# A change to a kernel

A Trainium2 kernel in Tile for eight cores. Each change is traced through the code before it is run; then its result is given, and at the end why.

## The inputs

From the reference program:

~~~python
D_MODEL = 1024
BATCH = 1
SEQ = 512
DEPTH = 1
DEC_BATCH = 1
DEC_SEQ = 512
PAST_LEN = 128
RET_HEADS = 4
RET_DK = 128
RET_DV = 256
RET_CHUNK = 128
ATT_GROUPS = ((128, 1), (512, 4), (2048, 16))
ATT_HEADS_PER_GROUP = 8
ATT_HEADS = ATT_HEADS_PER_GROUP * len(ATT_GROUPS)
ATT_DH = 64
N_EXPERTS = 16
EC_CAPACITY_FACTOR = 2
EXPERT_HIDDEN = 2048
ROPE_THETA = 10000.0
EPS = 1e-6
N_BRANCHES = 2
RQ = RET_HEADS * RET_DK
RV = RET_HEADS * RET_DV
AQ = ATT_HEADS * ATT_DH
A_OUT = ATT_HEADS_PER_GROUP * ATT_DH
IN_COLS = 2 * RQ + 2 * RV + 3 * AQ + N_BRANCHES * D_MODEL
kernel_name = "hybrid_retention_dilated_attn_ec_moe_encoder"
_drawn_inputs = setup_float32
def setup_float32(seed: int = 0) -> dict:
    key = jax.random.key(0)
    ks = jax.random.split(key, 20)
    f32 = jnp.float32
    def nrm(k, shape, scale):
        return jax.random.normal(k, shape, f32) * scale
    base_decay = jnp.log(1.0 - 2.0 ** (-5.0 - jnp.arange(RET_HEADS, dtype=f32)))
    return {
        "x_prompt": nrm(ks[0], (BATCH, SEQ, D_MODEL), 1.0),
        "x_sample": nrm(ks[1], (DEC_BATCH, DEC_SEQ, D_MODEL), 1.0),
        "norm_mix": 1.0 + nrm(ks[2], (DEPTH, D_MODEL), 0.02),
        "w_in": nrm(ks[3], (DEPTH, D_MODEL, IN_COLS), D_MODEL ** -0.5),
        "ret_log_decay_fwd": base_decay[None] * jnp.exp(nrm(ks[4], (DEPTH, RET_HEADS), 0.1)),
        "ret_log_decay_bwd": base_decay[None] * jnp.exp(nrm(ks[5], (DEPTH, RET_HEADS), 0.1)),
        "ret_norm": 1.0 + nrm(ks[6], (DEPTH, RV), 0.02),
        "w_ret_out": nrm(ks[7], (DEPTH, RV, D_MODEL), RV ** -0.5),
        "w_att_out": nrm(ks[8], (DEPTH, A_OUT, D_MODEL), A_OUT ** -0.5),
        "w_out": nrm(ks[9], (DEPTH, D_MODEL, D_MODEL), D_MODEL ** -0.5),
        "norm_ffn": 1.0 + nrm(ks[10], (DEPTH, D_MODEL), 0.02),
        "w_router": nrm(ks[11], (DEPTH, D_MODEL, N_EXPERTS), D_MODEL ** -0.5),
        "w_exp_gate": nrm(ks[12], (DEPTH, N_EXPERTS, D_MODEL, EXPERT_HIDDEN), D_MODEL ** -0.5),
        "w_exp_up": nrm(ks[13], (DEPTH, N_EXPERTS, D_MODEL, EXPERT_HIDDEN), D_MODEL ** -0.5),
        "w_exp_down": nrm(ks[14], (DEPTH, N_EXPERTS, EXPERT_HIDDEN, D_MODEL), EXPERT_HIDDEN ** -0.5),
        "norm_final": 1.0 + nrm(ks[15], (D_MODEL,), 0.02),
    }
def setup_float32(seed=0):
    import zlib
    import numpy as np
    out = dict(_drawn_inputs(seed))
    spreads = {}
    factors = {'norm_mix': 3.18, 'ret_norm': 4.974, 'norm_ffn': 3.349, 'norm_final': 2.857}
    for name, (base, spread) in spreads.items():
        noise = np.random.default_rng([zlib.crc32(name.encode()), seed]).standard_normal(out[name].shape)
        drawn = base * np.exp(spread * noise) if base else spread * noise
        out[name] = __import__('jax').numpy.asarray(drawn.astype(out[name].dtype))
    for name, factor in factors.items():
        out[name] = (out[name] * factor).astype(out[name].dtype)
    return out
def setup_inputs():
    return {k: jnp.asarray(v).astype(jnp.bfloat16) for k, v in setup_float32(0).items()}
~~~

## The kernel

This version passes the check below. Parts that the changes do not touch are left out, as marked.

~~~python
import math
import numpy as np
import concourse.bass as bass
from concourse import mybir
E8 = ("core_a", "core_b", "hbm")
BF = mybir.dt.bfloat16
F16 = mybir.dt.float16
F32 = mybir.dt.float32
I32 = mybir.dt.int32
ACT = mybir.ActivationFunctionType
ALU = mybir.AluOpType
AX = mybir.AxisListType
GROUPS = [list(range(8))]
EPS = 1e-6
def input_shard_spec():
    return {
        "w_exp_gate": (None, E8, None, None),
        "w_exp_up": (None, E8, None, None),
        "w_exp_down": (None, E8, None, None),
    }
def _tables():
# ... lines 22 to 24 left out
    c["id16"] = np.eye(128, dtype=np.float16)
    import ml_dtypes
    bf = ml_dtypes.bfloat16
    c["idbf"] = np.eye(128).astype(bf)
    perm = np.zeros((128, 2, 128), np.float16)
    for m in range(128):
        perm[(m + 64) % 128, 0, m] = 1
        perm[(m // 64) * 64 + (m % 64 + 32) % 64, 1, m] = 1
    c["perm"] = perm
# ... lines 34 to 39 left out
    c["trig_r"] = np.stack([np.cos(ang_r), np.sin(ang_r) * sg_r], 1).astype(np.float16)
    c["trig_a"] = np.stack([np.cos(ang_a), np.sin(ang_a) * sg_a], 1).astype(np.float16)
    d = np.arange(896)[None, :] - 384 - p[:, None]
    c["delta"] = np.stack([np.maximum(d, 0), np.maximum(-d, 0)], 1).astype(np.float16)
# ... lines 44 to 50 left out
    c["maskmax"] = mm.astype(bf)
    m1 = np.abs(p[:, None] - pp[None, :]) <= 64
    m2 = (p[:, None] - pp[None, :]) % 4 == 0
    m0 = np.abs(np.arange(256)[None, :] - 64 - p[:, None]) <= 64
    c["mask01"] = np.where(np.concatenate([m1, m2, m0, m1, m2, m0[:, 64:]], 1), 0, -1e30).astype(bf)
    wneg = np.zeros((128, 128), np.float32)
    wneg[[0, 1, 64, 65]] = -1
    c["wneg"] = wneg.astype(bf)
    f = np.zeros((128, 64 + 64 + 128), np.float32)
    f[:, 0:64] = np.arange(64)[None, :]
    f[:, 64:128] = (p[:, None] % 64) == np.arange(64)[None, :]
    f[:, 128:256] = (p[:, None] // 64) == (pp[None, :] // 64)
    c["f32c"] = f
    idx = 511 - (64 * np.arange(8)[None, :, None] + (p % 64)[:, None, None] + np.zeros((1, 1, 2)))
    c["idx"] = idx.astype(np.int32)
    return c
def kernel(tc, ins, outs, dbg=None):
    nc = tc.nc
    pid = nc.partition_id()
    s_id = pid % 2
    hh = pid // 2
    tabs = {k: nc.inline_tensor(v, name="tab_" + k) for k, v in _tables().items()}
    dts = {"id16": F16, "idbf": BF, "perm": F16, "trig_r": F16, "trig_a": F16, "delta": F16, "maskmax": BF,
           "mask01": BF, "wneg": BF, "f32c": F32, "idx": I32}
    w_in = ins["w_in"][0]
    import contextlib
    es = contextlib.ExitStack()
    with es, tc.manual_schedule(engines={mybir.EngineType.SP}):
        const = es.enter_context(tc.tile_pool(name="const", bufs=1))
        psum = es.enter_context(tc.tile_pool(name="psum", bufs=1, space=bass.MemoryType.PSUM))
        keep = es.enter_context(tc.tile_pool(name="keep", bufs=1))
        w1p = es.enter_context(tc.tile_pool(name="w1p", bufs=1))
        def mm_tile(name, shape=(128, 512), dt=F32):
            return psum.tile(list(shape), dt, name=name, tag="mm", bufs=6)
        def acc_tile(name):
            return psum.tile([128, 512], F32, name=name, tag="acc", bufs=2)
        T = {}
        def load_tab(pool, k, eng):
            a = tabs[k]
            T[k] = pool.tile(list(a.shape), dts[k], name="t_" + k)
            src = a.ap() if hasattr(a, "ap") and callable(a.ap) else a[:]
            eng.dma_start(out=T[k][:], in_=a[:])
        mhalf = const.tile([128, 1], F32, name="mhalf")
        nc.gpsimd.memset(mhalf[:], -0.5)
        def rsqrt(t, eps):
            nc.gpsimd.tensor_scalar(out=t[:], in0=t[:], scalar1=eps, scalar2=None, op0=ALU.add)
            nc.gpsimd.tensor_tensor(out=t[:], in0=t[:], in1=mhalf[:], op=ALU.pow)
        trig = {}
        def exchange(name, out, in_, **kw):
            with tc.collective(replica_groups=GROUPS, shared_outs=[out], sems=1, stream=name) as cc:
                inc = cc.remote_dma_broadcast_einops(out, in_, remote_sem=cc.sems[0], **kw)
                trig[name] = cc.last_trigger
                cc.wait_inc(cc.sems[0], inc, acquire=[out])
        x1 = keep.tile([128, 1024], F32, name="x1")
        gain_f = keep.tile([128, 1024], BF, name="gain_f")
        prob = keep.tile([128, 16], F32, name="prob")
        left = es.enter_context(contextlib.ExitStack())
        ring = left.enter_context(tc.tile_pool(name="ring", bufs=6))
# ... lines 109 to 161 stand in the diff
        gain_2 = p2.tile([128, 1024], BF, name="gain_2")
# ... lines 163 to 178 stand in the diff
            junk = mixp.tile([128, 1024], BF, name="junk", bufs=2)
            ss = mixp.tile([128, 1], F32, name="ss", bufs=2)
            nc.scalar.activation(out=junk[:], in_=src, func=ACT.Square, scale=1.0 / 32, accum_out=ss[:])
            rsqrt(ss, EPS)
            xn = mixp.tile([128, 1024], F16, name="xn", bufs=2)
            nc.vector.tensor_scalar(out=xn[:], in0=src, scalar1=ss[:], scalar2=None, op0=ALU.mult)
            ps = mm_tile("pst", (128, 8, 128), F16)
            for k in range(8):
# ... lines 187 to 211 stand in the diff
            ps = mm_tile("ps_vg")
            for k in range(8):
                nc.tensor.matmul(ps[:], lhsT=hT[:, k, i * 128:(i + 1) * 128], rhs=uB[:, k, :], start=(k == 0), stop=(k == 7))
            nc.scalar.activation(out=rv[:, i, :], in_=ps[:, 0:256], func=ACT.Copy)
# ... lines 216 to 233 stand in the diff
            for kt in range(4):
                nc.tensor.matmul(ps[:], lhsT=sd[:, kt, i * 128:(i + 1) * 128], rhs=rv[:, kt, :], start=(kt == 0), stop=(kt == 3))
            junk = mixp.tile([128, 256], BF, name="junk2", bufs=2)
            ss = mixp.tile([128, 1], F32, name="ssr", bufs=2)
# ... lines 238 to 243 stand in the diff
            for i in range(4):
                nc.tensor.transpose(ps[:, i * 128:(i + 1) * 128], gated[:, i, c * 128:(c + 1) * 128], T["id16"][:])
# ... lines 246 to 256 stand in the diff
            for sl in range(2):
                r = slice(64 * sl, 64 * sl + 64)
                nc.tensor.matmul(pm[sl][0][:], lhsT=qT[0][r, a::4], rhs=kT[0][r, :], start=True, stop=True)
                for g in (1, 2):
                    nc.tensor.matmul(pm[sl][1][:, (g - 1) * 128:g * 128], lhsT=qT[g][r, a::4], rhs=kT[g][r, a::4], start=True, stop=True)
            for sl in range(2):
                for h in range(2):
                    n = 512 if h == 0 else 256
# ... lines 265 to 270 stand in the diff
        nc.vector.tensor_tensor(out=mf[:], in0=mcol[:, :, :, 0], in1=mcol[:, :, :, 1], op=ALU.max)
# ... lines 272 to 284 stand in the diff
                nc.tensor.matmul(ps[:], lhsT=hT[:, k, i * 128:(i + 1) * 128], rhs=uC[:, k, 0:128], start=(k == 0), stop=(k == 7))
            ps2 = mm_tile("ps_v12", (128, 256))
            for k in range(8):
                nc.tensor.matmul(ps2[:], lhsT=hT[:, k, i::4], rhs=uC[:, k, 128:384], start=(k == 0), stop=(k == 7))
            for sl in range(2):
# ... lines 290 to 298 stand in the diff
            sc = [mm_tile(f"sc{sl}") for sl in range(2)]
            for sl in range(2):
                r = slice(64 * sl, 64 * sl + 64)
                for g in (1, 2):
                    o = slice((g - 1) * 128, g * 128)
                    nc.tensor.matmul(sc[sl][:, o], lhsT=kT[g][r, i::4], rhs=qT[g][r, i::4], start=True, stop=False)
                    nc.tensor.matmul(sc[sl][:, o], lhsT=T["wneg"][r, :], rhs=mrow[r, i::4], start=False, stop=True)
                o = slice(256, 256 + n0)
                nc.tensor.matmul(sc[sl][:, o], lhsT=kT[0][r, 128 * i:128 * i + 128], rhs=qT[0][r, lo:hi], start=True, stop=False)
                nc.tensor.matmul(sc[sl][:, o], lhsT=T["wneg"][r, :], rhs=mrow[r, lo:hi], start=False, stop=True)
            for sl in range(2):
                pt = ptall[:, 2 * i + sl, :]
                n = 256 + n0
                mo = 512 if i == 0 else 0
                sx = mixp.tile([128, 512], F32, name="sx", bufs=2)
# ... lines 314 to 359 stand in the diff
            nc.vector.scalar_tensor_tensor(out=u0[:], in0=gate[:, h * 512:h * 512 + 512], scalar=1.0, in1=pa[:], op0=ALU.add, op1=ALU.mult)
            nc.vector.scalar_tensor_tensor(out=u1[:], in0=gate[:, 1024 + h * 512:1024 + h * 512 + 512], scalar=1.0, in1=pb[:], op0=ALU.add, op1=ALU.mult)
            nc.vector.tensor_tensor(out=mg[:], in0=u0[:], in1=u1[:], op=ALU.add)
            ps = mm_tile("ps_mgt", (128, 4, 128), F16)
            for k in range(4):
                nc.tensor.transpose(ps[:, k, :], mg[:, k * 128:(k + 1) * 128], T["id16"][:])
            nc.scalar.activation(out=mt[:, h * 4:h * 4 + 4, :], in_=ps[:], func=ACT.Copy)
        ssx = p2.tile([128, 2], F32, name="ssx")
        for h in range(2):
            hs = slice(h * 512, h * 512 + 512)
            ps = mm_tile("ps_o")
            for k in range(8):
                nc.tensor.matmul(ps[:], lhsT=mt[:, k, :], rhs=w_o[h][:, k, :], start=(k == 0), stop=(k == 7))
            nc.vector.scalar_tensor_tensor(out=x1[:, hs], in0=ps[:], scalar=0.5, in1=xown[:, hs], op0=ALU.mult, op1=ALU.add)
            junk = p2.tile([128, 512], BF, name="junk4")
            nc.scalar.activation(out=junk[:], in_=x1[:, hs], func=ACT.Square, scale=1.0 / 32, accum_out=ssx[:, h:h + 1])
        rs = p2.tile([128, 1], F32, name="rs2")
        nc.vector.tensor_tensor(out=rs[:], in0=ssx[:, 0:1], in1=ssx[:, 1:2], op=ALU.add)
# ... lines 378 to 384 stand in the diff
        h2T = p2.tile([128, 8, 128], F16, name="h2T")
        nc.scalar.activation(out=h2T[:], in_=ps[:], func=ACT.Copy)
        ps = mm_tile("ps_r", (128, 16))
        for k in range(8):
            nc.tensor.matmul(ps[:], lhsT=h2T[:, k, :], rhs=w_r[:, k, :], start=(k == 0), stop=(k == 7))
        nm = p2.tile([128, 1], F32, name="nm")
        nc.vector.tensor_reduce(out=nm[:], in_=ps[:], axis=AX.X, op=ALU.max, negate=True)
        sm = p2.tile([128, 1], F32, name="sm")
        nc.scalar.activation(out=prob[:], in_=ps[:], func=ACT.Exp, bias=nm[:], accum_out=sm[:])
        nc.vector.reciprocal(out=sm[:], in_=sm[:])
# ... lines 395 to 400 stand in the diff
        rp = es.enter_context(tc.tile_pool(name="rank", bufs=1, reuse_waits="tile"))
        wgB = rp.tile([128, 8, 2048], BF, name="wgB")
        wuB = rp.tile([128, 8, 2048], BF, name="wuB")
        for q in range(4):
            for t, nm in ((wgB, "w_exp_gate"), (wuB, "w_exp_up")):
                wquarter(t, ins[nm][0, 1], q)
        key = rp.tile([128, 8, 2], F32, name="key")
        nc.vector.tensor_scalar(out=ac[:], in0=ac[:], scalar1=1e-30, scalar2=None, op0=ALU.max)
# ... lines 409 to 435 stand in the diff
            for d in range(4):
                dt = hf * 4 + d
                for r in range(8):
                    for s in range(2):
                        row = slice(64 * s, 64 * s + 64)
                        nc.tensor.matmul(pg[s][:, d, :, :], lhsT=h2a[row, r, dt * 128:(dt + 1) * 128], rhs=S[row, r, :, :], start=(r == 0), stop=(r == 7))
            for s in range(2):
                for e in range(2):
                    o, i_ = xsT[:, e, hf * 4:hf * 4 + 4, s, :], pg[s][:, :, e, :]
                    if s == 0:
# ... lines 446 to 467 stand in the diff
                wg, wu, wd = wgA, wuA, wdA
            else:
                wg, wu = wgB, wuB
                wd = w1p.tile([128, 16, 1024], BF, name="wdB", tag="w1")
                wdown(wd, ins["w_exp_down"][0, 1])
            hid = rp.tile([128, 16, 128], F16, name="hid", tag="hid")
            for q in range(4):
                pgt = mm_tile("pgt", (128, 4, 128))
                pup = mm_tile("pup", (128, 4, 128))
                for w, ps in ((wg, pgt), (wu, pup)):
                    for j in range(4):
                        f = q * 4 + j
                        for k in range(8):
                            nc.tensor.matmul(ps[:, j, :], lhsT=w[:, k, f * 128:(f + 1) * 128], rhs=xsT[:, e, k, :, :], start=(k == 0), stop=(k == 7))
# ... lines 482 to 503 stand in the diff
            nc.vector.tensor_tensor(out=x1[:, hs], in0=x1[:, hs], in1=py[h][:], op=ALU.add)
            junk = rp.tile([128, 512], BF, name="junk7", tag="jk", bufs=2)
            nc.scalar.activation(out=junk[:], in_=x1[:, hs], func=ACT.Square, scale=1.0 / 32, accum_out=ssf[:, h:h + 1])
        rf = rp.tile([128, 1], F32, name="rf")
        nc.vector.tensor_tensor(out=rf[:], in0=ssf[:, 0:1], in1=ssf[:, 1:2], op=ALU.add)
        rsqrt(rf, EPS)
        fin = rp.tile([128, 1024], BF, name="fin", tag="S")
        nc.vector.scalar_tensor_tensor(out=fin[:], in0=x1[:], scalar=rf[:], in1=gain_f[:], op0=ALU.mult, op1=ALU.mult)
        fa = w2p.tile([128, 8, 1024], BF, name="fa", tag="big")
        exchange("fin", fa[:], fin[:], repeat="R p f -> S p R f")
        for s in range(2):
            nc.sync.dma_start(out=outs[s][0].rearrange("(r p) d -> p r d", p=64), in_=fa[64 * s:64 * s + 64, :, :])
~~~

## The check

Each version is built for the chip and then run in the instruction-level simulator with its race detector on. The run must end, and the outputs must be finite and agree with the reference within bounds. A version can fail by a data race, a semaphore race, a deadlock, NaN or inf, wrong values, a read of memory that it has not written, or a refusal by the build. The simulator fills memory that was never written with NaN and refuses most reads of bytes that still belong to an earlier tile. Tile gives a tile its slot at its first write; tiles of one tag take their slots in the order in which the code first writes them, while other ready work may be reordered; a deadlock over slots is found when the kernel is built. The race detector takes semaphore waits and drains, with what follows from them, as order. Queue order serves between TensorE's matmuls and transposes, except in the row-tile case below; on another engine it does not order a compute instruction's write after an earlier compute instruction's read, whatever the distance. It also counts as data races, when nothing orders them, two engines on one PSUM bank and 32-partition quadrant, reads included; two matmuls from different row tiles of one tiling mode into one bank and quadrant; and two Pool instructions in which different Q7 cores both read or both write the same 16 partitions, the cores being counted from each operand's start partition. A wait on an engine's compute instruction covers its earlier compute instructions. Most reads of SBUF or PSUM bytes last written under another tensor's name are refused, padding included.

## Change 1, to the kernel above

~~~diff
--- before.py
+++ after.py
@@ -109,53 +109,63 @@
         p2 = left.enter_context(tc.tile_pool(name="p2", bufs=1))
         right = es.enter_context(contextlib.ExitStack())
         mixp = right.enter_context(tc.tile_pool(name="mix", bufs=1, side="right"))
-        xin = mixp.tile([128, 4, 1024], BF, name="xin", tag="xin")
+        xin = mixp.tile([128, 2, 4, 1024], BF, name="xin", tag="xin")
         gmix = mixp.tile([128, 8], BF, name="gmix")
+        for lo, hi in ((0, 1), (1, 2), (2, 4)):
+            for w, nm in enumerate(("x_prompt", "x_sample")):
+                nc.sync.dma_start(out=xin[:, w, lo:hi, :], in_=ins[nm][0, lo * 128:hi * 128, :].rearrange("(i p) d -> p i d", p=128), cond=(s_id == w))
+        load_tab(const, "id16", nc.scalar)
         nc.scalar.dma_start(out=gmix[:], in_=ins["norm_mix"][0].rearrange("(k p) -> p k", p=128), allow_slow_non_contiguous=True)
-        load_tab(const, "id16", nc.scalar)
-        for nm, want in (("x_prompt", 0), ("x_sample", 1)):
-            for i in range(4):
-                nc.scalar.dma_start(out=xin[:, i, :], in_=ins[nm][0, i * 128:(i + 1) * 128, :], cond=(s_id == want))
-        load_tab(mixp, "perm", nc.scalar)
-        load_tab(mixp, "trig_r", nc.scalar)
         def unit(name):
             return ring.tile([128, 8, 512], BF, name=name, tag="wr", bufs=6)
-        def wload(name, offs, w):
-            t = unit(name)
+        def wload(t, offs, w, js=None):
             for j, off in enumerate(offs):
-                nc.sync.dma_start(out=t[:, :, j * w:j * w + w], in_=w_in[:, bass.ds(off, w)].rearrange("(k p) c -> p k c", p=128))
-            return t
-        def dload(name, src, n=512):
-            t = unit(name)
+                if js is None or j in js:
+                    nc.sync.dma_start(out=t[:, :, j * w:j * w + w], in_=w_in[:, bass.ds(off, w)].rearrange("(k p) c -> p k c", p=128))
+        def dload(t, src, n=512):
             o = t[:] if n == 512 else t[:].rearrange("p k c -> p (k c)").rearrange("p (k c) -> p k c", c=n)
             kk = o.shape[1] // 2
             sv = src.rearrange("(k p) c -> p k c", p=128)
             for j in range(2):
                 nc.sync.dma_start(out=o[:, j * kk:j * kk + kk, :], in_=sv[:, j * kk:j * kk + kk, :])
             return o
-        uB = wload("uB", [hh * 256 + 1024, hh * 256 + 2048], 256)
-        uA = wload("uA", [hh * 128, hh * 128 + 512, hh * 128 + 3072, hh * 128 + 4608], 128)
+        uB, uA, uD, uC = [unit(n) for n in ("uB", "uA", "uD", "uC")]
+        oA = [hh * 128, hh * 128 + 512, hh * 128 + 3072, hh * 128 + 4608]
+        wload(uB, [hh * 256 + 1024, hh * 256 + 2048], 256)
+        wload(uA, oA, 128, (0, 1))
+        load_tab(mixp, "perm", nc.sync)
+        load_tab(mixp, "trig_r", nc.sync)
+        lg = mixp.tile([128, 2], BF, name="lg")
+        nc.sync.dma_start(out=lg[:, 0:1], in_=ins["ret_log_decay_fwd"][:, bass.ds(hh, 1)].to_broadcast([128, 1]), allow_slow_non_contiguous=True)
+        nc.sync.dma_start(out=lg[:, 1:2], in_=ins["ret_log_decay_bwd"][0:1, bass.ds(hh, 1)].to_broadcast([128, 1]), allow_slow_non_contiguous=True)
+        load_tab(mixp, "delta", nc.sync)
+        wload(uA, oA, 128, (2, 3))
         load_tab(mixp, "trig_a", nc.sync)
-        uD = wload("uD", [hh * 128 + 3584, hh * 128 + 5120, hh * 128 + 4096, hh * 128 + 5632], 128)
-        uC = wload("uC", [hh * 128 + 6144 + 512 * g for g in range(3)], 128)
-        for k in ("maskmax", "idbf", "wneg", "mask01"):
-            load_tab(mixp, k, nc.sync)
+        wload(uD, [hh * 128 + 3584, hh * 128 + 5120, hh * 128 + 4096, hh * 128 + 5632], 128)
         xown = p2.tile([128, 1024], BF, name="xown")
         nc.sync.dma_start(out=xown[0:64, :], in_=ins["x_prompt"][0, bass.ds(pid * 64, 64), :])
         nc.sync.dma_start(out=xown[64:128, :], in_=ins["x_sample"][0, bass.ds(pid * 64, 64), :])
-        gateW = [dload(f"ug{c}", w_in[:, 7680 + c * 512:8192 + c * 512]) for c in range(2)]
+        gret = mixp.tile([128, 2], BF, name="gret")
+        nc.sync.dma_start(out=gret[:], in_=ins["ret_norm"][0, bass.ds(hh * 256, 256)].rearrange("(c p) -> p c", p=128), allow_slow_non_contiguous=True)
+        for k in ("maskmax", "idbf"):
+            load_tab(mixp, k, nc.sync)
+        gateW = [dload(unit(f"ug{c}"), w_in[:, 7680 + c * 512:8192 + c * 512]) for c in range(2)]
+        wload(uC, [hh * 128 + 6144 + 512 * g for g in range(3)], 128)
+        for k in ("wneg", "mask01"):
+            load_tab(mixp, k, nc.sync)
         def wquarter(t, src, q):
             sv = src[:, q * 512:(q + 1) * 512].rearrange("(k p) c -> p k c", p=128)
-            for j in range(2):
-                nc.sync.dma_start(out=t[:, 4 * j:4 * j + 4, q * 512:(q + 1) * 512], in_=sv[:, 4 * j:4 * j + 4, :])
-        def wquarters(t, src):
-            for q in range(4):
-                wquarter(t, src, q)
-        def wdown(t, src):
-            for q in range(8):
-                nc.sync.dma_start(out=t[:, 2 * q:2 * q + 2, :], in_=src[q * 256:(q + 1) * 256, :].rearrange("(k p) c -> p k c", p=128))
+            return [nc.sync.dma_start(out=t[:, 4 * j:4 * j + 4, q * 512:(q + 1) * 512], in_=sv[:, 4 * j:4 * j + 4, :]) for j in range(2)]
+        def wdown(t, src, qs=range(8)):
+            return [nc.sync.dma_start(out=t[:, 2 * q:2 * q + 2, :], in_=src[q * 256:(q + 1) * 256, :].rearrange("(k p) c -> p k c", p=128)) for q in qs]
+        def gated_by(dma, name):
+            tc.add_manual_dep(dma.ins, trig[name].ins.name, mybir.DependencyInfo(mybir.DependencyClass.Sync, mybir.DependencyReason.DATA), reason="load queues behind the exchange")
         wgA = w1p.tile([128, 8, 2048], BF, name="wgA", tag="w1")
-        wquarters(wgA, ins["w_exp_gate"][0, 0])
+        for q in range(2):
+            wquarter(wgA, ins["w_exp_gate"][0, 0], q)
+        gateW += [dload(unit(f"ug{c}"), w_in[:, 7680 + c * 512:8192 + c * 512]) for c in range(2, 4)]
+        for q in range(2, 4):
+            wquarter(wgA, ins["w_exp_gate"][0, 0], q)
         w_r = p2.tile([128, 8, 16], BF, name="w_r")
         nc.sync.dma_start(out=w_r[:], in_=ins["w_router"][0].rearrange("(k p) c -> p k c", p=128), allow_slow_non_contiguous=True)
         nc.sync.dma_start(out=gain_f[:], in_=ins["norm_final"][:].unsqueeze(0).to_broadcast([128, 1024]))
@@ -163,16 +173,10 @@
         nc.sync.dma_start(out=gain_2[:], in_=ins["norm_ffn"][0:1, :].to_broadcast([128, 1024]))
         load_tab(const, "f32c", nc.sync)
         load_tab(const, "idx", nc.sync)
-        gateW += [dload(f"ug{c}", w_in[:, 7680 + c * 512:8192 + c * 512]) for c in range(2, 4)]
-        w_ro = [dload(f"uro{h}", ins["w_ret_out"][0, :, h * 512:h * 512 + 512]) for h in range(2)]
-        w_ao = dload("uao", ins["w_att_out"][0], 1024)
-        w_o = [dload(f"uo{h}", ins["w_out"][0, :, h * 512:h * 512 + 512]) for h in range(2)]
-        load_tab(mixp, "delta", nc.scalar)
-        lg = mixp.tile([128, 2], BF, name="lg")
-        nc.scalar.dma_start(out=lg[:, 0:1], in_=ins["ret_log_decay_fwd"][:, bass.ds(hh, 1)].to_broadcast([128, 1]), allow_slow_non_contiguous=True)
-        nc.scalar.dma_start(out=lg[:, 1:2], in_=ins["ret_log_decay_bwd"][0:1, bass.ds(hh, 1)].to_broadcast([128, 1]), allow_slow_non_contiguous=True)
-        gret = mixp.tile([128, 2], BF, name="gret")
-        nc.scalar.dma_start(out=gret[:], in_=ins["ret_norm"][0, bass.ds(hh * 256, 256)].rearrange("(c p) -> p c", p=128), allow_slow_non_contiguous=True)
+        t_ro0, t_ao, t_ro1, t_o0, t_o1 = [unit(n) for n in ("uro0", "uao", "uro1", "uo0", "uo1")]
+        w_ro = [dload(t, ins["w_ret_out"][0, :, h * 512:h * 512 + 512]) for h, t in ((0, t_ro0), (1, t_ro1))]
+        w_ao = dload(t_ao, ins["w_att_out"][0], 1024)
+        w_o = [dload(t, ins["w_out"][0, :, h * 512:h * 512 + 512]) for h, t in ((0, t_o0), (1, t_o1))]
         hT = mixp.tile([128, 8, 512], F16, name="hT")
         hTo = p2.tile([128, 8, 128], F16, name="hTo")
         def norm_T(src, dst):
@@ -187,25 +191,36 @@
                 nc.tensor.transpose(ps[:, k, :], xn[:, k * 128:(k + 1) * 128], T["id16"][:])
             nc.vector.tensor_tensor(out=dst, in0=ps[:], in1=gmix[:].unsqueeze(2).to_broadcast([128, 8, 128]), op=ALU.mult)
         for i in range(4):
-            norm_T(xin[:, i, :], hT[:, :, i * 128:(i + 1) * 128])
-        def proj_T(w, name):
-            ps = mm_tile(name)
+            norm_T(xin[:, bass.ds(s_id, 1), i, :].rearrange("p a d -> p (a d)"), hT[:, :, i * 128:(i + 1) * 128])
+        rots = {}
+        def rot_a(w, scale, name):
+            ps = mm_tile("ps_" + name)
             for k in range(8):
                 nc.tensor.matmul(ps[:], lhsT=w[:, k, :], rhs=hT[:, k, :], start=(k == 0), stop=(k == 7))
-            return ps
-        def rotate(w, tab, pi, scale, name):
-            ps = proj_T(w, "ps_" + name)
-            xs = mixp.tile([128, 512], F16, name="rot_x", bufs=2)
+            xs = mixp.tile([128, 512], F16, name="rot_x", bufs=3)
             nc.scalar.activation(out=xs[:], in_=ps[:], func=ACT.Copy, scale=scale)
+            rots[name] = xs
+        def rot_b(tab, pi, name):
+            xs = rots[name]
             sw = mm_tile("sw_" + name)
             nc.tensor.matmul(sw[:], lhsT=T["perm"][:, pi, :], rhs=xs[:], start=True, stop=True)
             t1 = mixp.tile([128, 512], F16, name="rot_a", bufs=2)
-            nc.vector.tensor_tensor(out=t1[:], in0=xs[:], in1=tab[:, 0, :], op=ALU.mult)
+            nc.vector.tensor_tensor(out=t1[:], in0=xs[:], in1=T[tab][:, 0, :], op=ALU.mult)
             t2 = mixp.tile([128, 512], F16, name="rot_b", bufs=2)
-            nc.vector.tensor_tensor(out=t2[:], in0=sw[:], in1=tab[:, 1, :], op=ALU.mult)
+            nc.vector.tensor_tensor(out=t2[:], in0=sw[:], in1=T[tab][:, 1, :], op=ALU.mult)
             o = mixp.tile([128, 512], F16, name=name)
             nc.vector.tensor_tensor(out=o[:], in0=t1[:], in1=t2[:], op=ALU.add)
             return o
+        qT, kT = [None] * 3, [None] * 3
+        aw = ((uA, 256), (uD, 0), (uD, 256))
+        def qa(g):
+            rot_a(aw[g][0][:, :, aw[g][1]:aw[g][1] + 128], 0.125, f"aq{g}")
+        def ka(g):
+            rot_a(aw[g][0][:, :, aw[g][1] + 128:aw[g][1] + 256], 1.0, f"ak{g}")
+        def qb(g):
+            qT[g] = rot_b("trig_a", 1, f"aq{g}")
+        def kb(g):
+            kT[g] = rot_b("trig_a", 1, f"ak{g}")
         rv = mixp.tile([128, 4, 256], F16, name="rv")
         gg = mixp.tile([128, 4, 256], F16, name="gg")
         for i in range(4):
@@ -216,18 +231,25 @@
             th = mixp.tile([128, 256], F32, name="th", bufs=2)
             nc.scalar.activation(out=th[:], in_=ps[:, 256:512], func=ACT.Tanh, scale=0.5)
             nc.vector.scalar_tensor_tensor(out=gg[:, i, :], in0=th[:], scalar=1.0, in1=ps[:, 256:512], op0=ALU.add, op1=ALU.mult)
-        rq = rotate(uA[:, :, 0:128], T["trig_r"], 0, 1.0, "rq")
-        rk = rotate(uA[:, :, 128:256], T["trig_r"], 0, 128 ** -0.5, "rk")
+        rot_a(uA[:, :, 0:128], 1.0, "rq")
+        rot_a(uA[:, :, 128:256], 128 ** -0.5, "rk")
         dz = mixp.tile([128, 896], F32, name="dz")
         dec = mixp.tile([128, 896], F16, name="dec")
         nc.vector.tensor_scalar(out=dz[:], in0=T["delta"][:, 0, :], scalar1=lg[:, 0:1], scalar2=None, op0=ALU.mult)
         nc.vector.scalar_tensor_tensor(out=dz[:], in0=T["delta"][:, 1, :], scalar=lg[:, 1:2], in1=dz[:], op0=ALU.mult, op1=ALU.add)
         nc.scalar.activation(out=dec[:], in_=dz[:], func=ACT.Exp)
+        rq = rot_b("trig_r", 0, "rq")
+        qa(0)
+        rk = rot_b("trig_r", 0, "rk")
+        ka(0)
+        qb(0)
         sd = mixp.tile([128, 4, 512], F16, name="sd")
         for kt in range(4):
             ps = mm_tile("ps_rs")
             nc.tensor.matmul(ps[:], lhsT=rk[:, kt * 128:(kt + 1) * 128], rhs=rq[:], start=True, stop=True)
             nc.vector.tensor_tensor(out=sd[:, kt, :], in0=ps[:], in1=dec[:, 384 - 128 * kt:896 - 128 * kt], op=ALU.mult)
+        qa(1)
+        kb(0)
         gated = mixp.tile([128, 4, 256], F16, name="gated")
         for i in range(4):
             ps = mm_tile("ps_ro", (128, 256))
@@ -238,6 +260,9 @@
             nc.scalar.activation(out=junk[:], in_=ps[:], func=ACT.Square, scale=2.0 / 16, accum_out=ss[:])
             rsqrt(ss, 4 * EPS)
             nc.vector.scalar_tensor_tensor(out=gated[:, i, :], in0=ps[:], scalar=ss[:], in1=gg[:, i, :], op0=ALU.mult, op1=ALU.mult)
+        norm_T(xown[:], hTo[:])
+        ka(1)
+        qb(1)
         rsend = mixp.tile([128, 2, 512], F16, name="rsend")
         for c in range(2):
             ps = mm_tile("ps_gt", (128, 512), F16)
@@ -246,11 +271,18 @@
             nc.vector.tensor_scalar(out=rsend[:, c, :], in0=ps[:], scalar1=gret[:, c:c + 1], scalar2=None, op0=ALU.mult)
         rrecv = p2.tile([128, 2, 8, 64], F16, name="rrecv")
         exchange("ret", rrecv[:], rsend[:].rearrange("p c (s t) -> p c s t", s=8), rearrange="R p c S t -> S p c R t")
-        norm_T(xown[:], hTo[:])
-        qT, kT = [], []
-        for g, (u, o) in enumerate(((uA, 256), (uD, 0), (uD, 256))):
-            qT.append(rotate(u[:, :, o:o + 128], T["trig_a"], 1, 0.125, f"aq{g}"))
-            kT.append(rotate(u[:, :, o + 128:o + 256], T["trig_a"], 1, 1.0, f"ak{g}"))
+        qa(2)
+        kb(1)
+        ka(2)
+        qb(2)
+        gate = p2.tile([128, 2048], F16, name="gate")
+        def gate_chunk(c):
+            ps = mm_tile("ps_g")
+            for k in range(8):
+                nc.tensor.matmul(ps[:], lhsT=hTo[:, k, :], rhs=gateW[c][:, k, :], start=(k == 0), stop=(k == 7))
+            nc.scalar.activation(out=gate[:, c * 512:(c + 1) * 512], in_=ps[:], func=ACT.Tanh, scale=0.5)
+        gate_chunk(0)
+        kb(2)
         mcol = mixp.tile([128, 4, 2, 2], F32, name="mcol")
         for a in range(4):
             pm = [[mm_tile(f"pm{sl}{h}", (128, 512 if h == 0 else 256)) for h in range(2)] for sl in range(2)]
@@ -265,6 +297,8 @@
                     junk = mixp.tile([128, 512], BF, name="junk3", bufs=2)
                     nc.vector.tensor_tensor_reduce(out=junk[:, 0:n], in0=pm[sl][h][:], in1=T["maskmax"][:, a, h * 512:h * 512 + n], scale=1.0,
                                                    scalar=-3e38, op0=ALU.add, op1=ALU.max, accum_out=mcol[:, a, sl, h:h + 1])
+            if a < 3:
+                gate_chunk(a + 1)
         min_ = mixp.tile([128, 4, 128], BF, name="min_")
         nc.gpsimd.memset(min_[:], 0.0)
         mf = mixp.tile([128, 4, 2], F32, name="mf")
@@ -272,13 +306,9 @@
         mview = min_[:].rearrange("p a (s c) -> p a s c", s=2)
         nc.vector.tensor_copy(out=mview[:, :, :, 0], in_=mf[:])
         nc.vector.tensor_tensor(out=mview[:, :, :, 1], in0=mf[:], in1=mview[:, :, :, 0], op=ALU.subtract)
-        mrow = mixp.tile([128, 512], BF, name="mrow")
-        ps = mm_tile("ps_mt", (128, 512), BF)
-        for a in range(4):
-            nc.tensor.transpose(ps[:, a * 128:(a + 1) * 128], min_[:, a, :], T["idbf"][:])
-        nc.vector.tensor_copy(out=mrow[:].rearrange("q (p a) -> q a p", a=4), in_=ps[:].rearrange("q (a p) -> q a p", a=4))
         va = mixp.tile([128, 4, 3, 2, 128], F16, name="va")
         nc.gpsimd.memset(va[:], 1.0)
+        mrow = mixp.tile([128, 512], BF, name="mrow")
         for i in range(4):
             ps = mm_tile("ps_v0", (128, 128))
             for k in range(8):
@@ -290,9 +320,22 @@
                 o = 64 * sl
                 nc.scalar.activation(out=va[:, i, 0, sl, o:o + 64], in_=ps[:, o:o + 64], func=ACT.Copy)
                 nc.scalar.activation(out=va[:, i, 1:3, sl, o:o + 64], in_=ps2[:].rearrange("p (g c) -> p g c", g=2)[:, :, o:o + 64], func=ACT.Copy)
+            if i == 2:
+                ps = mm_tile("ps_mt", (128, 512), BF)
+                for a in range(4):
+                    nc.tensor.transpose(ps[:, a * 128:(a + 1) * 128], min_[:, a, :], T["idbf"][:])
+                nc.vector.tensor_copy(out=mrow[:].rearrange("q (p a) -> q a p", a=4), in_=ps[:].rearrange("q (a p) -> q a p", a=4))
         po = [acc_tile(f"po{sl}") for sl in range(2)]
         pts = {}
         ptall = mixp.tile([128, 8, 512], F16, name="ptall", tag="xin")
+        def pv(i, sl):
+            lo, hi = max(0, 128 * i - 64), min(512, 128 * i + 192)
+            for g in (1, 2, 0):
+                if g == 0:
+                    o, rr = po[sl][:, lo:hi], pts[i, sl][:, 256:256 + hi - lo]
+                else:
+                    o, rr = po[sl][:, i::4], pts[i, sl][:, (g - 1) * 128:g * 128]
+                nc.tensor.matmul(o, lhsT=va[:, i, g, sl, :], rhs=rr, start=(i == 0 and g == 1), stop=(i == 3 and g == 0), skip_group_check=True)
         for i in range(4):
             lo, hi = max(0, 128 * i - 64), min(512, 128 * i + 192)
             n0 = hi - lo
@@ -314,46 +357,45 @@
                 nc.vector.tensor_tensor(out=sx[:, 0:n], in0=sc[sl][:, 0:n], in1=T["mask01"][:, mo:mo + n], op=ALU.add)
                 nc.scalar.activation(out=pt[:, 0:n], in_=sx[:, 0:n], func=ACT.Exp)
                 pts[i, sl] = pt
+            if i > 0:
+                for sl in range(2):
+                    pv(i - 1, sl)
+        for sl in range(2):
+            pv(3, sl)
         asend = mixp.tile([128, 512], F16, name="asend")
+        dn = mixp.tile([128, 512], F32, name="dn")
+        rec = mixp.tile([128, 512], F32, name="rec")
+        nc.scalar.activation(out=dn[0:64, :], in_=po[0][64:128, :], func=ACT.Copy)
+        nc.scalar.activation(out=dn[64:128, :], in_=po[1][0:64, :], func=ACT.Copy)
+        nc.vector.reciprocal(out=rec[:], in_=dn[:])
         for sl in range(2):
-            first = True
-            for g in (1, 2, 0):
-                for i in range(4):
-                    lo, hi = max(0, 128 * i - 64), min(512, 128 * i + 192)
-                    if g == 0:
-                        o, rr = po[sl][:, lo:hi], pts[i, sl][:, 256:256 + hi - lo]
-                    else:
-                        o, rr = po[sl][:, i::4], pts[i, sl][:, (g - 1) * 128:g * 128]
-                    nc.tensor.matmul(o, lhsT=va[:, i, g, sl, :], rhs=rr, start=first, stop=(g == 0 and i == 3), skip_group_check=True)
-                    first = False
-            num, den = (slice(0, 64), slice(64, 128)) if sl == 0 else (slice(64, 128), slice(0, 64))
-            rec = mixp.tile([128, 512], F32, name=f"rec{sl}")
-            nc.vector.reciprocal(out=rec[num, :], in_=po[sl][den, :])
+            num = slice(64 * sl, 64 * sl + 64)
             nc.vector.tensor_tensor(out=asend[num, :], in0=po[sl][num, :], in1=rec[num, :], op=ALU.mult)
         arecv = p2.tile([128, 8, 64], F16, name="arecv")
         exchange("att", arecv[:], asend[:].rearrange("p (s t) -> p s t", s=8), rearrange="R p S t -> S p R t")
-        gate = p2.tile([128, 2048], F16, name="gate")
-        for c in range(4):
-            ps = mm_tile("ps_g")
-            for k in range(8):
-                nc.tensor.matmul(ps[:], lhsT=hTo[:, k, :], rhs=gateW[c][:, k, :], start=(k == 0), stop=(k == 7))
-            nc.scalar.activation(out=gate[:, c * 512:(c + 1) * 512], in_=ps[:], func=ACT.Tanh, scale=0.5)
         right.close()
         w2p = es.enter_context(tc.tile_pool(name="w2p", bufs=1, side="right", reuse_waits="tile"))
         h2a = w2p.tile([128, 8, 1024], F16, name="h2a", tag="big")
         wuA = w2p.tile([128, 8, 2048], BF, name="wuA", tag="w2")
         wdA = w2p.tile([128, 16, 1024], BF, name="wdA", tag="w3")
-        wquarters(wuA, ins["w_exp_up"][0, 0])
-        wdown(wdA, ins["w_exp_down"][0, 0])
+        for q in range(4):
+            d = wquarter(wuA, ins["w_exp_up"][0, 0], q)
+            if q == 0:
+                gated_by(d[0], "att")
+        wdown(wdA, ins["w_exp_down"][0, 0], range(4))
         mt = p2.tile([128, 8, 128], F16, name="mt")
+        pas, pbs = [], []
+        for h in range(2):
+            pas.append(mm_tile("ps_ba"))
+            for j in range(8):
+                nc.tensor.matmul(pas[h][:], lhsT=rrecv[:, j % 2, 2 * (j // 2):2 * (j // 2) + 2, :], rhs=w_ro[h][:, j, :], start=(j == 0), stop=(j == 7))
+        for h in range(2):
+            pbs.append(mm_tile("ps_bb"))
+            for j in range(4):
+                nc.tensor.matmul(pbs[h][:], lhsT=arecv[:, 2 * j:2 * j + 2, :], rhs=w_ao[:, j, h * 512:h * 512 + 512], start=(j == 0), stop=(j == 3))
         for h in range(2):
             hs = slice(h * 512, h * 512 + 512)
-            pa = mm_tile("ps_ba")
-            for j in range(8):
-                nc.tensor.matmul(pa[:], lhsT=rrecv[:, j % 2, 2 * (j // 2):2 * (j // 2) + 2, :], rhs=w_ro[h][:, j, :], start=(j == 0), stop=(j == 7))
-            pb = mm_tile("ps_bb")
-            for j in range(4):
-                nc.tensor.matmul(pb[:], lhsT=arecv[:, 2 * j:2 * j + 2, :], rhs=w_ao[:, j, hs], start=(j == 0), stop=(j == 3))
+            pa, pb = pas[h], pbs[h]
             u0 = p2.tile([128, 512], F32, name="u0")
             u1 = p2.tile([128, 512], F32, name="u1")
             mg = p2.tile([128, 512], F16, name="mg")
@@ -378,7 +420,6 @@
         rsqrt(rs, EPS)
         h2 = p2.tile([128, 1024], F16, name="h2")
         nc.vector.scalar_tensor_tensor(out=h2[:], in0=x1[:], scalar=rs[:], in1=gain_2[:], op0=ALU.mult, op1=ALU.mult)
-        exchange("h2", h2a[:], h2[:], repeat="R p f -> S p R f")
         ps = mm_tile("ps_h2t", (128, 8, 128), F16)
         for k in range(8):
             nc.tensor.transpose(ps[:, k, :], h2[:, k * 128:(k + 1) * 128], T["id16"][:])
@@ -395,6 +436,8 @@
         nc.vector.tensor_scalar(out=prob[:], in0=prob[:], scalar1=sm[:], scalar2=None, op0=ALU.mult)
         ac = keep.tile([128, 8, 2], F32, name="ac")
         exchange("aff", ac[:], prob[:].rearrange("p (s e) -> p s e", s=8), rearrange="R p S e -> S p R e")
+        exchange("h2", h2a[:], h2[:], repeat="R p f -> S p R f")
+        gated_by(wdown(wdA, ins["w_exp_down"][0, 0], range(4, 8))[0], "h2")
         if dbg is not None:
             dbg(locals())
         left.close()
@@ -409,27 +452,28 @@
         keyi = key[:].bitcast(I32)
         nc.vector.tensor_scalar(out=keyi, in0=ac[:].bitcast(I32), scalar1=-512, scalar2=None, op0=ALU.bitwise_and)
         nc.vector.tensor_tensor(out=keyi, in0=keyi, in1=T["idx"][:], op=ALU.bitwise_or)
-        nkey = rp.tile([128, 8, 2], F32, name="nkey")
-        nc.vector.tensor_scalar(out=nkey[:], in0=key[:], scalar1=-1.0, scalar2=None, op0=ALU.mult)
         rank = rp.tile([128, 8, 2], F32, name="rank")
         iota64, id2, bones = T["f32c"][:, 0:64], T["f32c"][:, 64:128], T["f32c"][:, 128:256]
+        S = rp.tile([128, 8, 2, 64], F16, name="S", tag="S")
         for e in range(2):
+            eng = nc.vector if e == 0 else nc.gpsimd
             ex = rp.tile([128, 8, 64], F32, name=f"ex{e}", tag="sg", bufs=2)
-            nc.vector.tensor_tensor(out=ex[:], in0=key[:, :, e:e + 1].to_broadcast([128, 8, 64]), in1=id2.unsqueeze(1).to_broadcast([128, 8, 64]), op=ALU.mult)
+            eng.tensor_tensor(out=ex[:], in0=key[:, :, e:e + 1].to_broadcast([128, 8, 64]), in1=id2.unsqueeze(1).to_broadcast([128, 8, 64]), op=ALU.mult)
             pk = mm_tile(f"pk{e}")
             nc.tensor.matmul(pk[:], lhsT=bones, rhs=ex[:].rearrange("p r t -> p (r t)"), start=True, stop=True)
-            for r in range(8):
-                if r % 2 == 0:
-                    junk = rp.tile([128, 512], BF, name="junk5", tag="jk", bufs=2)
-                    nc.vector.tensor_scalar(out=junk[:], in0=pk[:], scalar1=key[:, r, e:e + 1], scalar2=0.0, op0=ALU.is_gt, op1=ALU.add, accum_out=rank[:, r, e:e + 1])
-                else:
-                    junk = rp.tile([128, 512], BF, name="junk6", tag="jk", bufs=2)
-                    nc.scalar.activation(out=junk[:], in_=pk[:], func=ACT.Sign, bias=nkey[:, r, e:e + 1], accum_out=rank[:, r, e:e + 1])
-        rodd = rank[:].rearrange("p (r two) e -> p r two e", two=2)[:, :, 1, :]
-        nc.vector.tensor_scalar(out=rodd, in0=rodd, scalar1=0.5, scalar2=255.5, op0=ALU.mult, op1=ALU.add)
-        S = rp.tile([128, 8, 2, 64], F16, name="S", tag="S")
-        nc.vector.tensor_tensor(out=S[:].rearrange("p r e t -> p (r e) t"), in0=iota64.unsqueeze(1).to_broadcast([128, 16, 64]),
-                                in1=rank[:].rearrange("p r e -> p (r e)").unsqueeze(2).to_broadcast([128, 16, 64]), op=ALU.is_equal)
+            rkd = rp.tile([128, 4], F32, name=f"rkd{e}")
+            rka = rp.tile([128, 4], F32, name=f"rka{e}")
+            for r in range(4):
+                junk = rp.tile([128, 512], BF, name="junk5", tag="jk", bufs=2)
+                nc.vector.tensor_scalar(out=junk[:], in0=pk[:], scalar1=key[:, r, e:e + 1], scalar2=0.0, op0=ALU.is_gt, op1=ALU.add, accum_out=rkd[:, r:r + 1])
+                junk = rp.tile([128, 512], BF, name="junk6", tag="ja", bufs=2)
+                nc.scalar.activation(out=junk[:], in_=pk[:], func=ACT.Sign, scale=-1.0, bias=key[:, 4 + r, e:e + 1], accum_out=rka[:, r:r + 1])
+            nc.vector.tensor_copy(out=rank[:, 0:4, e], in_=rkd[:])
+            nc.vector.tensor_scalar(out=rank[:, 4:8, e], in0=rka[:], scalar1=-0.5, scalar2=255.5, op0=ALU.mult, op1=ALU.add)
+        for e in range(2):
+            eng = nc.gpsimd if e == 0 else nc.vector
+            eng.tensor_tensor(out=S[:, :, e, :], in0=iota64.unsqueeze(1).to_broadcast([128, 8, 64]),
+                              in1=rank[:, :, e:e + 1].to_broadcast([128, 8, 64]), op=ALU.is_equal)
         xsT = rp.tile([128, 2, 8, 2, 64], F16, name="xsT")
         for hf in range(2):
             pg = [mm_tile(f"pg{s}", (128, 4, 2, 64)) for s in range(2)]
@@ -446,22 +490,23 @@
                         nc.vector.tensor_copy(out=o, in_=i_)
                     else:
                         nc.scalar.activation(out=o, in_=i_, func=ACT.Copy)
-        rown = rp.tile([128, 8, 2], F32, name="rown")
-        exchange("rank", rown[:], rank[:], rearrange="R p S e -> S p R e")
-        cw = rp.tile([128, 16, 128], F16, name="cw", tag="hid")
-        nc.gpsimd.memset(cw[:], 0.0)
-        for s in range(2):
-            row = slice(64 * s, 64 * s + 64)
-            o = cw[row, :, 64 * s:64 * s + 64]
-            nc.vector.tensor_tensor(out=o, in0=iota64[row].unsqueeze(1).to_broadcast([64, 16, 64]),
-                                    in1=rown[row].rearrange("p r e -> p (r e)").unsqueeze(2).to_broadcast([64, 16, 64]), op=ALU.is_equal)
-            nc.vector.tensor_tensor(out=o, in0=o, in1=prob[row].unsqueeze(2).to_broadcast([64, 16, 64]), op=ALU.mult)
         cwT = rp.tile([128, 16, 128], F16, name="cwT")
-        for q in range(4):
-            ps = mm_tile("ps_cw", (128, 4, 128), F16)
-            for j in range(4):
-                nc.tensor.transpose(ps[:, j, :], cw[:, q * 4 + j, :], T["id16"][:])
-            nc.vector.tensor_copy(out=cwT[:, q * 4:q * 4 + 4, :], in_=ps[:])
+        def combine_weights():
+            rown = rp.tile([128, 8, 2], F32, name="rown")
+            exchange("rank", rown[:], rank[:], rearrange="R p S e -> S p R e")
+            cw = rp.tile([128, 16, 128], F16, name="cw")
+            nc.gpsimd.memset(cw[:], 0.0)
+            for s in range(2):
+                row = slice(64 * s, 64 * s + 64)
+                o = cw[row, :, 64 * s:64 * s + 64]
+                nc.vector.tensor_tensor(out=o, in0=iota64[row].unsqueeze(1).to_broadcast([64, 16, 64]),
+                                        in1=rown[row].rearrange("p r e -> p (r e)").unsqueeze(2).to_broadcast([64, 16, 64]), op=ALU.is_equal)
+                nc.vector.tensor_tensor(out=o, in0=o, in1=prob[row].unsqueeze(2).to_broadcast([64, 16, 64]), op=ALU.mult)
+            for q in range(4):
+                ps = mm_tile("ps_cw", (128, 4, 128), F16)
+                for j in range(4):
+                    nc.tensor.transpose(ps[:, j, :], cw[:, q * 4 + j, :], T["id16"][:])
+                nc.vector.tensor_copy(out=cwT[:, q * 4:q * 4 + 4, :], in_=ps[:])
         py = [acc_tile(f"py{h}") for h in range(2)]
         for e in range(2):
             if e == 0:
@@ -482,22 +527,40 @@
                 sg = rp.tile([128, 4, 128], F32, name="sg", tag="sg", bufs=2)
                 nc.scalar.activation(out=sg[:], in_=pgt[:], func=ACT.Silu)
                 nc.vector.tensor_tensor(out=hid[:, q * 4:q * 4 + 4, :], in0=sg[:], in1=pup[:], op=ALU.mult)
-            oe = rp.tile([128, 1024], F16, name="oe", bufs=2)
-            for h in range(2):
-                ps = mm_tile("ps_d")
-                for f in range(16):
-                    nc.tensor.matmul(ps[:], lhsT=hid[:, f, :], rhs=wd[:, f, h * 512:h * 512 + 512], start=(f == 0), stop=(f == 15))
-                nc.scalar.activation(out=oe[:, h * 512:h * 512 + 512], in_=ps[:], func=ACT.Copy)
+                if e == 0 and q == 1:
+                    combine_weights()
             if e == 0:
                 oa = w2p.tile([128, 8, 1024], F16, name="oa0", tag="big")
+                oe = rp.tile([128, 1024], F16, name="oe0")
+                for h in range(2):
+                    ps = mm_tile("ps_d")
+                    for f in range(16):
+                        nc.tensor.matmul(ps[:], lhsT=hid[:, f, :], rhs=wd[:, f, h * 512:h * 512 + 512], start=(f == 0), stop=(f == 15))
+                    nc.scalar.activation(out=oe[:, h * 512:h * 512 + 512], in_=ps[:], func=ACT.Copy)
+                exchange("oe0", oa[:], oe[:], repeat="R p f -> S p R f")
             else:
-                late = w2p.tile([128, 2, 8, 1024], F16, name="late", tag="w2")
-                oa = late[:, 0]
-            exchange(f"oe{e}", oa[:, :, :], oe[:], repeat="R p f -> S p R f")
-            for h in range(2):
-                for r in range(8):
-                    nc.tensor.matmul(py[h][:], lhsT=cwT[:, 2 * r + e, :], rhs=oa[:, r, h * 512:h * 512 + 512],
-                                     start=(e == 0 and r == 0), stop=(e == 1 and r == 7), skip_group_check=True)
+                late = w2p.tile([128, 8192], F16, name="late", tag="w2")
+                off = 0
+                pieces = []
+                for n, (c0, w) in enumerate(((0, 512), (512, 256), (768, 256))):
+                    ps = mm_tile("ps_d", (128, w))
+                    for f in range(16):
+                        nc.tensor.matmul(ps[:], lhsT=hid[:, f, :], rhs=wd[:, f, c0:c0 + w], start=(f == 0), stop=(f == 15))
+                    oe = rp.tile([128, w], F16, name=f"oe1{n}")
+                    nc.scalar.activation(out=oe[:], in_=ps[:], func=ACT.Copy)
+                    ob = late[:, off:off + 8 * w].rearrange("p (r f) -> p r f", r=8)
+                    off += 8 * w
+                    exchange(f"oe1{n}", ob, oe[:], repeat="R p f -> S p R f")
+                    pieces.append((c0, w, ob))
+                    if n == 0:
+                        for h in range(2):
+                            for r in range(8):
+                                nc.tensor.matmul(py[h][:], lhsT=cwT[:, 2 * r, :], rhs=oa[:, r, h * 512:h * 512 + 512], start=(r == 0), stop=False, skip_group_check=True)
+                for c0, w, ob in pieces:
+                    h = c0 // 512
+                    for r in range(8):
+                        nc.tensor.matmul(py[h][:, c0 - 512 * h:c0 - 512 * h + w], lhsT=cwT[:, 2 * r + 1, :], rhs=ob[:, r, :],
+                                         start=False, stop=(r == 7 and c0 + w == 512 * h + 512), skip_group_check=True)
         ssf = rp.tile([128, 2], F32, name="ssf")
         for h in range(2):
             hs = slice(h * 512, h * 512 + 512)
~~~

### Trace

1. The diff in order.
 - `xin` becomes `[128, 2, 4, 1024]`, one half per condition, loaded on SP; tables and small loads move to SP.
 - `wload`/`dload` take tiles; tag `wr` (6 slots) gets a new first-write order.
 - `wquarter`/`wdown` return DMAs; `gated_by` adds edges to exchange triggers.
 - `norm_T` reads `xin[:, bass.ds(s_id, 1), i, :]`.
 - `rotate` splits into `rot_a`/`rot_b`, `rot_x` bufs=3; `norm_T(xown)` moves up.
 - Gate chunks move between score blocks; `mrow` goes inside the V loop.
 - `pv` interleaves the accumulations on `po`; `dn`/`rec` replace `rec{sl}`.
 - `pas`/`pbs` are hoisted; the h2 exchange follows aff.
 - The rank count is split into `rkd`/`rka`, `S` between Vector and Pool.
 - `combine_weights` runs inside expert 0, and `cw` loses tag `hid`.
 - Expert 1's output goes in three pieces into `late`.

2. `xin`. Is an unwritten half read? On a core with s_id = 1 the conditions write `xin[:, 1, ...]`, rows 0:1, 1:2, 2:4, so all four i. The reader takes index `s_id`, the same value as `cond=(s_id == w)`. Half 0 stays unwritten and no printed line reads it. `ptall` reuses the slot at 8 KiB of 16; its reads are `256:256+hi-lo` and `0:256`, and `pt[:, 0:n]` with n = 256+n0 writes all of them first.

3. Ring slots, with SP in code order. First writes: uB, uA, uD, ug0, ug1, uC fill six. ug2 needs uB, whose last reader is the `ps_vg` loop; that needs xin, id16, gmix, all queued earlier or on the scalar queue. ug3 needs uA: last reader `ka(0)`, with `trig_a`, `perm` and `delta` already ahead on SP. uro0 needs uD, last read in `ka(2)`; `gret`, needed by rsend before it, is loaded earlier. uro1, uao, uo0, uo1 take ug0 to ug3, released by chunk 0 before the a loop and by chunks 1 to 3 in it; `maskmax` was loaded before ug0. `wneg` and `mask01` precede ug2. No load that unblocks a release stands behind the load that waits for it.

4. `rot_x` with three slots: rq, rk, then after `rot_b` rq comes aq0, after rk comes ak0, after `qb(0)` aq1, after `kb(0)` ak1. Then qb1, aq2, kb1, ak2, qb2, kb2. At most three live: rk is freed before ak0 is written, so the order is satisfiable. `T[tab]` is looked up at call time, after loading.

5. PSUM `mm`, six slots. One a trip holds four `pm` and then one `ps_g`. In the merge, pas0, pas1, pbs0, pbs1 are four live; `ps_mgt` adds one or two. In expert 0 at q = 1, `pgt` and `pup` are consumed before `ps_cw`. Each waiting tile has a releasing reader earlier in code.

6. `po` accumulation. i=0, g=1 has start, clears the bank's bits and sets columns 0::4. g=2 adds there. g=0 writes 0:192, adding on set columns and overwriting the others. i=1, g=1 on 1::4 adds below 192 and overwrites above. i=3 ends with columns 320:512 and stop. The Trainium skill's PSUM page states that a matmul without first_mm adds or overwrites column by column, so the sums are right. The slots sl = 0, 1 are separate banks and every matmul uses all 128 rows.

7. Denominators: ScalarE copies `po[0][64:128]` into `dn[0:64]` and `po[1][0:64]` into `dn[64:128]`, so all of `dn` is written before `reciprocal`. The final multiply has one PSUM input. The ScalarE reads and Vector reads of one `po` bank are ordered by the bank tracker.

8. Rank arithmetic. Sign of key − pk sums to L − G, with L + G = 511, hence G = 255.5 − 0.5·sum, matching `scalar1=-0.5, scalar2=255.5`. `rank[:, 0:4]` and `rank[:, 4:8]` are both written by Vector before `S`. Pool operands of `ex1` and `S[:, :, 0, :]` are all SBUF and start at partition 0, so each core keeps its own 16 partitions.

9. py: expert 0 part has `start=(r == 0)` over all 512 columns. Pieces (0,512), (512,256), (768,256) add with start=False into h = 0, 1, 1 at columns 0, 0, 256. `late` offsets are 0, 4096, 6144, ending at 8192, its length.

10. Gating edges. `wuA`'s first load waits for the att trigger, which stands earlier in code and takes its data from `asend`. The second wdown waits for the h2 trigger, also earlier, and `rp` loads follow. No trigger depends on a later SP load: `w_r`, `w_o` and `gain_2` come before. `cw` no longer shares `hid`, which is needed because `hid` is half written when `cw` appears.

11. Space, in bytes, tiles padded to 32. Left pools in the mixing phase: const 1376, keep 6272, w1p 32768, ring 49152, p2 25984, sum 115552. The mix pool, taking `maskmax` as 4×768, sums to 105408. Total 220960, about 215.8 KiB. Late phase: const, keep and w1p 40416, w2p 81920, rank pool about 96640, total 218976, 213.8 KiB. The earlier version reaches 211744 and 212768.
 The Trainium skill's SBUF page gives 224 KiB active (229376) and about 208 usable after the 16 KiB descriptor scratch. Both totals fit the first figure and exceed the second by 6 to 8 KiB. The printed lines do not show which reserve the builder keeps; every load here is issued from SP or ACT, and the scratch is for software descriptors. This remains open, a real risk of refusal.

12. Weighing: ordering, slots, masks and arithmetic all close. The riskiest new access is the register-indexed read of `xin`, closed by `cond=(s_id == w)`. The one open fault is space against a 208 KiB limit, which would end the build before anything else. With no fault established in dataflow, a pass is the likelier forecast, with refusal for space next.

Verdict before the run: it passes the check (chance of passing: 66 in 100).

### Result

The version was refused by the build.

~~~text
AssertionError: tensor_tensor on nc.gpsimd: is_equal with in0 dt.float32, in1 dt.float32 and out dt.float16 has no Pool-engine datapath: with a floating-point out the Pool engine runs only pow, or add, subtract and mult on floating-point inputs (neuron-cc: NCC_IBIR766 "the Pool engine only supports pow/add/subtract/mult for float TensorTensor", or NCC_IXCG966 / NCC_IXCG083 when in0 is a 32- or 64-bit integer); use nc.vector.tensor_tensor
~~~

## Trying a fix

The message refuses a `tensor_tensor` on `nc.gpsimd`: `is_equal`, both inputs float32, output float16. In the last rank loop, change 1 sets `eng = nc.gpsimd if e == 0 else nc.vector`, so at e = 0 Pool compares `iota64` with `rank[:, :, 0:1]`, both F32, and writes the F16 tile `S`. In a `tensor_tensor` with a floating-point output Pool runs only pow, or add, subtract and mult on floating-point inputs. Before the change one Vector instruction built all of `S`. A repair can give the e = 0 comparison to Vector, as the message advises; another output float type would not help. The per-expert split can stay. The other printed switch, `eng` for `ex`, uses `mult` with F32 throughout, and `rsqrt` uses add and pow, so neither has the slip.

~~~diff
--- before.py
+++ after.py
@@ -472,7 +472,6 @@
             nc.vector.tensor_scalar(out=rank[:, 4:8, e], in0=rka[:], scalar1=-0.5, scalar2=255.5, op0=ALU.mult, op1=ALU.add)
         for e in range(2):
-            eng = nc.gpsimd if e == 0 else nc.vector
-            eng.tensor_tensor(out=S[:, :, e, :], in0=iota64.unsqueeze(1).to_broadcast([128, 8, 64]),
-                              in1=rank[:, :, e:e + 1].to_broadcast([128, 8, 64]), op=ALU.is_equal)
+            nc.vector.tensor_tensor(out=S[:, :, e, :], in0=iota64.unsqueeze(1).to_broadcast([128, 8, 64]),
+                                    in1=rank[:, :, e:e + 1].to_broadcast([128, 8, 64]), op=ALU.is_equal)
         xsT = rp.tile([128, 2, 8, 2, 64], F16, name="xsT")
         for hf in range(2):
~~~

Both halves of `S` now come from Vector with the same operands and values, and no printed Pool instruction keeps a float comparison. The patch adds no tile and no cross-engine access. The remaining risk is a fault that the refusal hid: the mixing phase totals 220960 bytes per partition, above 208 KiB though below 224 KiB, and a stricter builder limit would refuse it. The slot orders and sums closed in the trace, so a pass is somewhat likelier. Chance of passing: 66 in 100.

The patched version was refused by the build.

~~~text
ValueError: Not enough space for pool "mix" with 102.9375 kb per partition, max_allocated=0 in MemoryType.SB. There was 95 kb per partition left
Pool allocated at kernel.py:111
~~~

### A second try, on top of the first

The first fault is gone; space, which trace step 11 left open, now shows. Pool `mix` asks for 102.9375 kb, which is the trace's 105408 bytes, and only 95 kb (97280 bytes) is left beside the left pools. Change 1 set this off: `xin` doubled to 16384 bytes, `rot_x` got a third buffer, and `dn` was added. At least 8128 bytes must go. The late phase has the same fault: its 218976 bytes exceed the 212832 that the message implies, through `ja`, an untagged `cw` and more `oe` tiles. Tiles with disjoint lives can share slots: `va` after `xin`, `ptall` after `hT`, `dn` after `dz`, `rec` after `sd`; later `cw`, `oe0` and `oe10` in `S`, and `junk6` in `jk`. That keeps the change's schedule and both halves of `xin`.

~~~diff
--- before.py
+++ after.py
@@ -178,5 +178,5 @@
         w_ao = dload(t_ao, ins["w_att_out"][0], 1024)
         w_o = [dload(t, ins["w_out"][0, :, h * 512:h * 512 + 512]) for h, t in ((0, t_o0), (1, t_o1))]
-        hT = mixp.tile([128, 8, 512], F16, name="hT")
+        hT = mixp.tile([128, 8, 512], F16, name="hT", tag="hT")
         hTo = p2.tile([128, 8, 128], F16, name="hTo")
         def norm_T(src, dst):
@@ -234,5 +234,5 @@
         rot_a(uA[:, :, 0:128], 1.0, "rq")
         rot_a(uA[:, :, 128:256], 128 ** -0.5, "rk")
-        dz = mixp.tile([128, 896], F32, name="dz")
+        dz = mixp.tile([128, 896], F32, name="dz", tag="dz")
         dec = mixp.tile([128, 896], F16, name="dec")
         nc.vector.tensor_scalar(out=dz[:], in0=T["delta"][:, 0, :], scalar1=lg[:, 0:1], scalar2=None, op0=ALU.mult)
@@ -244,5 +244,5 @@
         ka(0)
         qb(0)
-        sd = mixp.tile([128, 4, 512], F16, name="sd")
+        sd = mixp.tile([128, 4, 512], F16, name="sd", tag="sd")
         for kt in range(4):
             ps = mm_tile("ps_rs")
@@ -307,5 +307,5 @@
         nc.vector.tensor_copy(out=mview[:, :, :, 0], in_=mf[:])
         nc.vector.tensor_tensor(out=mview[:, :, :, 1], in0=mf[:], in1=mview[:, :, :, 0], op=ALU.subtract)
-        va = mixp.tile([128, 4, 3, 2, 128], F16, name="va")
+        va = mixp.tile([128, 4, 3, 2, 128], F16, name="va", tag="xin")
         nc.gpsimd.memset(va[:], 1.0)
         mrow = mixp.tile([128, 512], BF, name="mrow")
@@ -328,5 +328,5 @@
         po = [acc_tile(f"po{sl}") for sl in range(2)]
         pts = {}
-        ptall = mixp.tile([128, 8, 512], F16, name="ptall", tag="xin")
+        ptall = mixp.tile([128, 8, 512], F16, name="ptall", tag="hT")
         def pv(i, sl):
             lo, hi = max(0, 128 * i - 64), min(512, 128 * i + 192)
@@ -364,6 +364,6 @@
             pv(3, sl)
         asend = mixp.tile([128, 512], F16, name="asend")
-        dn = mixp.tile([128, 512], F32, name="dn")
-        rec = mixp.tile([128, 512], F32, name="rec")
+        dn = mixp.tile([128, 512], F32, name="dn", tag="dz")
+        rec = mixp.tile([128, 512], F32, name="rec", tag="sd")
         nc.scalar.activation(out=dn[0:64, :], in_=po[0][64:128, :], func=ACT.Copy)
         nc.scalar.activation(out=dn[64:128, :], in_=po[1][0:64, :], func=ACT.Copy)
@@ -467,5 +467,5 @@
                 junk = rp.tile([128, 512], BF, name="junk5", tag="jk", bufs=2)
                 nc.vector.tensor_scalar(out=junk[:], in0=pk[:], scalar1=key[:, r, e:e + 1], scalar2=0.0, op0=ALU.is_gt, op1=ALU.add, accum_out=rkd[:, r:r + 1])
-                junk = rp.tile([128, 512], BF, name="junk6", tag="ja", bufs=2)
+                junk = rp.tile([128, 512], BF, name="junk6", tag="jk", bufs=2)
                 nc.scalar.activation(out=junk[:], in_=pk[:], func=ACT.Sign, scale=-1.0, bias=key[:, 4 + r, e:e + 1], accum_out=rka[:, r:r + 1])
             nc.vector.tensor_copy(out=rank[:, 0:4, e], in_=rkd[:])
@@ -494,5 +494,5 @@
             rown = rp.tile([128, 8, 2], F32, name="rown")
             exchange("rank", rown[:], rank[:], rearrange="R p S e -> S p R e")
-            cw = rp.tile([128, 16, 128], F16, name="cw")
+            cw = rp.tile([128, 16, 128], F16, name="cw", tag="S")
             nc.gpsimd.memset(cw[:], 0.0)
             for s in range(2):
@@ -531,5 +531,5 @@
             if e == 0:
                 oa = w2p.tile([128, 8, 1024], F16, name="oa0", tag="big")
-                oe = rp.tile([128, 1024], F16, name="oe0")
+                oe = rp.tile([128, 1024], F16, name="oe0", tag="S")
                 for h in range(2):
                     ps = mm_tile("ps_d")
@@ -546,5 +546,5 @@
                     for f in range(16):
                         nc.tensor.matmul(ps[:], lhsT=hid[:, f, :], rhs=wd[:, f, c0:c0 + w], start=(f == 0), stop=(f == 15))
-                    oe = rp.tile([128, w], F16, name=f"oe1{n}")
+                    oe = rp.tile([128, w], F16, name=f"oe1{n}", tag="S" if n == 0 else f"oe1{n}")
                     nc.scalar.activation(out=oe[:], in_=ps[:], func=ACT.Copy)
                     ob = late[:, off:off + 8 * w].rearrange("p (r f) -> p r f", r=8)
~~~

Sharing takes 6144, 2048 and 2048 bytes off `mix`, leaving 95168 against 97280. The rank pool falls by 7168 to 89472, so the late total is 211808, below the 212768 of the version that passed. Each new tenant is written after its predecessor's last use in code, so no slot cycle appears, and `va` and `cw` are filled before they are read. A data race or further refusal not yet reached is the main risk; a pass is more likely. Chance of passing: 75 in 100.

The patched version passed the check.

The run confirms that the build accepts the patched version and that the check passes; it was not run on a chip. Both refusals are cured, not silenced. Given up are Pool's half of `S` and some freedom of order between tiles that now share slots. The late-phase sharing was tested only together with the rest.

Two readings in the second try are false. "`dn` was added" cost no bytes: `dn` and `rec` replace two `rec{sl}` tiles of 2048 each. "more `oe` tiles" cost none either: the four take 4096, as the old two buffers did.

## Why change 1 failed

The rule that decides the first refusal comes from the build's message, and the lines were safe before because Vector made the whole one-hot. The Pool multiply that makes `ex1` is within the rule, and the patched version keeps it.

The second refusal follows another rule: all SBUF pools open at once share one per-partition budget, and tiles of different tags, unless placed with `offset=`, add up even when their lives never overlap. Adding the left pools to what the message leaves gives about 208 KiB, the usable figure on the Trainium skill's SBUF page. Of the growth in `mix`, 8192 bytes are `xin` and 1024 are `rot_x`. Before the change the phase took 211744 bytes and fitted.

On a chip. The build refuses this version, so no program exists and nothing reaches a chip.

The trace in hindsight. Step 8 stopped short. It says "Pool operands of `ex1` and `S[:, :, 0, :]` are all SBUF and start at partition 0", so it tested memory and partitions and assumed that the operation itself was legal on Pool. Reading operation, dtypes and engine together would have exposed the new pairing, given the builder's rule. Step 12 repeated the gap by finding no established fault. It also called space "the one open fault" that "would end the build before anything else"; the Pool comparison was a second fault, and the build reported it first.

Step 11's doubt about space was right: once the first refusal was cured, the build refused the pool `mix` at exactly the size the step had counted. Its earlier totals, 211744 and 212768, both fit under about 208 KiB, by the message 212832 bytes, the second with 64 bytes to spare. With both new totals above that figure, space deserved more weight than step 12 gave it. Whether the late phase alone would have been refused was not run.

To carry over. When a change moves a tensor_tensor to Pool, check the operation together with input and output dtypes, not only memory and partitions. By the message, a comparison with a floating-point output is refused there, while an F32 multiply is allowed. When a count of space passes the usable figure, treat it as a likely refusal, and look for tiles with disjoint lives that can share a tag.
